# A change to a kernel

A Trainium2 kernel in Tile. Each change is traced through the code before it is run; then its result is given, and at the end why.

## The inputs

From the reference program:

~~~python
D_MODEL = 1024
BATCH = 1
SEQ = 1024
DEPTH = 2
CHUNK = 64
Q_BLOCK = 128
FOX_HEADS = 8
FOX_HEAD_DIM = 64
FOX_WIDTH = FOX_HEADS * FOX_HEAD_DIM
POOL_WINDOWS = (2, 4, 8, 16)
POOL_GROUPS = len(POOL_WINDOWS)
POOL_WIDTH = D_MODEL - FOX_WIDTH
POOL_GROUP_DIM = POOL_WIDTH // POOL_GROUPS
EVEN_IN_WIDTH = 3 * FOX_WIDTH + FOX_HEADS + POOL_WIDTH
LRU_WIDTH = D_MODEL
LRU_HEADS = 4
LRU_HEAD_DIM = LRU_WIDTH // LRU_HEADS
CONV_WIDTH = 4
LRU_C = 8.0
D_FF = -(-8 * D_MODEL // (3 * 256)) * 256
RMS_EPS = 1e-6
DEPTH_2 = 1
MLSTM_HEADS = 4
MLSTM_WIDTH = D_MODEL
MLSTM_HEAD_DIM = MLSTM_WIDTH // MLSTM_HEADS
MLSTM_CHUNK = 128
S5_WIDTH = D_MODEL // 2
S5_GROUP = 16
S5_GROUPS = S5_WIDTH // S5_GROUP
S5_STATE = 64
DT_MIN = 0.001
DT_MAX = 0.1
N_BRANCHES = 2
NORM_EPS = 1e-6
IN_TOTAL = 3 * MLSTM_WIDTH + 2 * MLSTM_HEADS + 2 * S5_WIDTH + N_BRANCHES * D_MODEL
_first_inputs = second_inputs
_narrow_inputs = second_inputs
_drawn_inputs = setup_inputs
def setup_inputs(seed=0):
    out = dict(first_inputs(seed))
    for name, value in second_inputs(seed + 1).items():
        if name != "x":
            out[name + "_2"] = value
    return out
def setup_inputs(seed=0):
    import zlib
    import numpy as np
    out = dict(_drawn_inputs(seed))
    spreads = {}
    factors = {'od_b_a': 22.238, 'od_b_x': 8.0, 'b_i_2': 3.681, 'b_glu_2': 2.885}
    for name, (base, spread) in spreads.items():
        noise = np.random.default_rng([zlib.crc32(name.encode()), seed]).standard_normal(out[name].shape)
        drawn = base * np.exp(spread * noise) if base else spread * noise
        out[name] = __import__('jax').numpy.asarray(drawn.astype(out[name].dtype))
    for name, factor in factors.items():
        out[name] = (out[name] * factor).astype(out[name].dtype)
    return out
~~~

## The kernel

This version passes the check below. Parts that the changes do not touch are left out, as marked.

~~~python
from contextlib import ExitStack
from itertools import chain
import numpy as np
import concourse.bass as bass
import concourse.tile as tile
from concourse import mybir
from concourse._compat import with_exitstack
from concourse.masks import make_identity
F32 = mybir.dt.float32
F32R = mybir.dt.float32r
I32 = mybir.dt.int32
BF16 = mybir.dt.bfloat16
# ... lines 13 to 17 left out
NT = 8
T = 512
# ... lines 20 to 22 left out
NEG = -1e30
GATE, UP, DOWN = 0, 22, 0
PI = 3.141592653589793
MAGIC = 12582912.0
def f(ap):
    return ap.bitcast(F32)
# ... lines 29 to 35 left out
class Weights:
# ... lines 37 to 44 left out
    def part(self, k0):
        return Weights(self.parts, self.q, self.k0 + k0)
class Model:
    def __init__(self, ctx, tc, io, slots=27, nt2=18):
        self.tc, self.nc, self.io = tc, tc.nc, io
# ... lines 50 to 66 left out
    bg = ()
# ... lines 68 to 79 left out
    def drain(self, g=None):
        if g is None:
            while self.bg:
                self.tick()
            return
        for _ in g:
            pass
        self.bg = [e for e in self.bg if e[0] is not g]
    def start(self, g, rate=1):
        self.bg = list(self.bg) + [[g, rate, 0]]
        return g
    def setup(self):
        pass
    def col(self, name, k, n=1):
        o = self.io["pvmap"][name] + k
        return self.pv[:, o:o + n]
    def _t(self, shape, dt, tag, bufs, name):
        return self.p.tile(list(shape), dt, tag=tag, bufs=bufs, name=name)
    def t4(self, name, shape=(128, 2, T), dt=F32R):
        return self._t(shape, dt, "t4", self.nslots, name)
    def t2(self, name, shape=(128, T), dt=F32):
        return self._t(shape, dt, "t2", self.nt2, name)
    def pair(self, name):
        return Pair(self.t2(name, dt=F32R), self.t2(name, dt=F32R))
    def small(self, name, shape, dt=F32, bufs=2):
        return self._t(shape, dt, name, bufs, name)
    def ps(self, name, shape=(128, T), dt=F32):
        return self.pp.tile(list(shape), dt, tag="ps", bufs=3, name=name)
# ... lines 108 to 135 left out
    def wquad(self, s0, s1, rest=False):
        G = self.nc.gpsimd
# ... lines 138 to 141 left out
        def split(n, raw):
            w[n] = Weights([self.wsplit(raw)], q)
# ... lines 144 to 150 left out
        with self.early(self.ahead):
            t4 = self.p.tile([128, 4, 128], F32, tag="ws1", bufs=1, name="ws1")[:, :q]
# ... lines 153 to 165 left out
    def mm3(self, ps, sp, xs, wk0=0, order=None, part=(0, None), bg=0):
# ... lines 167 to 175 left out
    def split(self, src, name, scale=1.0, dst=None, low=None):
        nc = self.nc
        t = dst if dst is not None else self.t4(name)
        nc.scalar.activation(t[:, 0], src, AF.Copy, scale=scale)
        if isinstance(scale, float) and scale == 1.0:
            (low or nc.vector).tensor_tensor(t[:, 1], src, f(t[:, 0]), ALU.subtract)
        else:
            nc.vector.scalar_tensor_tensor(t[:, 1], src, scale, f(t[:, 0]), ALU.mult, ALU.subtract)
        return t
# ... lines 185 to 191 left out
    def colsum(self, ss):
        pst = self.pn("sst")
        ss = ss if isinstance(ss, list) else [ss]
# ... lines 195 to 199 left out
    def rstd(self, ss, inv_n, eps=None, pool=False):
# ... lines 201 to 214 left out
        for _ in range(3):
# ... lines 216 to 224 left out
    def bcast(self, r):
        pb = self.pn("rb")
        for b in range(4):
            self.nc.tensor.transpose(pb[:, 128 * b:128 * b + 128], r[:, b:b + 1].to_broadcast([128, 128]), self.ident)
        return pb
    def norm_steps(self, h, gname, gi, out):
        nc = self.nc
        pb = self.bcast(self.r[h])
        for k in range(NT):
            t = self.t2("xt")
            nc.sync.dma_start(t, self.x[h][k])
            nc.vector.scalar_tensor_tensor(t, t, self.col(gname, gi * NT + k), pb, ALU.mult, ALU.mult)
            out.append(self.split(t, "xs", low=nc.vector if k % 2 else nc.gpsimd))
            yield
    def stats_steps(self, h):
        ss = None
        for k in range(NT):
            t = self.t2("xt")
            self.nc.sync.dma_start(t, self.x[h][k])
            ss = self.sumsq_step(ss, t)
            yield
        yield
        self.r[h] = self.rstd(ss, 1.0 / D)
# ... lines 248 to 257 left out
    def first_raw(self, ts, gname, gi):
        nc = self.nc
        out, ss = [], None
        for k in range(NT):
            g = self.col(gname, gi * NT + k)
            x = self.t4("xg")
            nc.scalar.activation(x[:, 0], ts[k], AF.Copy, scale=g)
            nc.vector.scalar_tensor_tensor(x[:, 1], ts[k], g, f(x[:, 0]), ALU.mult, ALU.subtract)
# ... lines 266 to 268 left out
            if ss is not None:
                (nc.vector if k % 2 else nc.gpsimd).tensor_tensor(q, q, ss, ALU.add)
            ss = q
        with self.early(300):
            rb = self.t2("rbs")
            nc.scalar.activation(rb, self.bcast(self.rstd(ss, 1.0 / D, pool=True)), AF.Copy)
        return out, rb
    def first_norm(self, ts, rb, gname, gi, out):
        nc = self.nc
        for k in range(NT):
            t = ts[k]
# ... lines 280 to 286 stand in the diff
            for k in range(NT):
                nc.sync.dma_start(pre[k], self.x[h][k])
        yield
        yield
        rs = self.rstd(ss, 1.0 / D)
        yield
        pb = self.bcast(rs)
        s2, new = None, dst or self.xres[h]
        for k in range(NT):
            mf = m[k // 2][:, k % 2]
            nc.vector.scalar_tensor_tensor(mf, mf, self.col(gname, gi * NT + k), pb, ALU.mult, ALU.mult)
            if last:
                t = pre[k]
# ... lines 300 to 306 stand in the diff
            yield
        self.x[h] = new
        if dst is None:
            yield
            self.r[h] = self.rstd(s2, 1.0 / D)
    def finish(self, *a, rate=1, **k):
        self.fin = self.start(self.finish_steps(*a, **k), rate)
    def finished(self):
        self.drain(self.fin)
    def proj_begin(self, w, xs, order, g, n=1):
        out = []
        for c in range(n):
            out.append((self.ps("po"), self.wtile(w[c])))
            for i in range(NT - 1):
                self.mm3(*out[c], xs, order=order, part=(i, i + 1))
                if i % n == 0:
                    next(g, None)
        self.drain(g)
        return out
    def proj_out(self, w, xs, order=None, begun=(), last=False):
        nc = self.nc
        m, ss = [], None
        for c in range(8):
            if c % 2 == 0:
                m.append(self.t4("m", dt=F32))
            mt = m[-1][:, c % 2]
            ps, sp = begun[c] if c < len(begun) else (self.ps("po"), self.wtile(w[c]))
            self.mm3(ps, sp, xs, order=order, part=(-1 if c < len(begun) else 0, None), bg=1)
            if last and c == 7:
                ss = [ss, self.sumsq_step(None, ps)]
            nc.scalar.activation(mt, ps, AF.Copy)
            if not (last and c == 7):
                ss = self.sumsq_step(ss, mt)
        return m, ss
    def sum_steps(self, load, q, B):
        nc = self.nc
        have = "b11" in B
        names = ("b11", "b21", "b22", "t1", "t2", "t3", "t4")
        for n in names:
            B.setdefault(n, [])
        for k in range(q):
# ... lines 348 to 352 left out
            nc.vector.tensor_tensor(t, b, a, ALU.subtract)
            if not have:
                B["b11"].append(self.split(a, "b11"))
            B["t1"].append(self.split(t, "st1"))
            nc.gpsimd.tensor_tensor(b, d, b, ALU.subtract)
            yield
            B["b22"].append(self.split(d, "b22", low=nc.gpsimd))
# ... lines 360 to 366 stand in the diff
            B["t4"].append(self.split(c, "st4", dst=self.pair("st4") if k == q - 1 else None))
            yield
    def prod(self, ps, w, xs, start, bg):
        nc = self.nc
        n = len(xs)
        for k in range(n):
            h, l = w.h(k), w.l(k)
            nc.tensor.matmul(ps, h, xs[k][:, 0], start=start and k == 0, stop=False, skip_group_check=not start)
            nc.tensor.matmul(ps, h, xs[k][:, 1], start=False, stop=False, skip_group_check=not start)
            nc.tensor.matmul(ps, l, xs[k][:, 0], start=False, stop=k == n - 1, skip_group_check=not start)
            self.tick(bg / n)
    def quad(self, w, B, sink, bank, m1=None, bg=0.3):
        nc = self.nc
        Y, Z, X = bank("qy"), bank("qz"), bank("qx")
        rest = m1 is not None
        cp = lambda o, i: nc.scalar.activation(o, i, AF.Copy)
        if not rest:
            self.prod(Y, w["a11"], B["b11"], True, bg)
            m1 = self.t2("qm1")
            cp(m1, Y)
        self.prod(Z, w["s1"], B["t1"], True, bg)
        v5 = self.t2("qv5")
        cp(v5, Z)
        self.prod(Y, w["s2"], B["t2"], rest, bg)
# ... lines 391 to 395 left out
        self.prod(Z, w["s4"], B["b22"], False, bg)
        sink(0, 1, Z, u2)
        self.prod(Y, w["s3"], B["t3"], False, bg)
# ... lines 399 to 405 left out
        if rest:
            self.prod(X, w["a22"], B["t4"], True, bg)
            sink(1, 0, X, u3)
        else:
            self.prod(X, w["a12"], B["b21"], True, bg)
            sink(0, 0, X, m1)
            self.prod(Y, w["a22"], B["t4"], False, bg)
            sink(1, 0, Y, None)
    def norm_keep(self, h, gname, gi, B, keep):
# ... lines 415 to 417 left out
        for k in range(NT):
            t = self.t2("xt")
            nc.sync.dma_start(t, self.x[h][k])
            nc.vector.scalar_tensor_tensor(t, t, self.col(gname, gi * NT + k), pb, ALU.mult, ALU.mult)
            nc.sync.dma_start(keep[k], t)
            B["b11" if k < NT // 2 else "b21"].append(self.split(t, "xs", low=nc.vector if k % 2 else nc.gpsimd))
            yield
    def ffn_sums(self, gname, gi, B, keep):
        nc = self.nc
        pb = self.bcast(self.r[1])
        def load(k, h):
            t = self.t2("xt")
            if h == 0:
                nc.sync.dma_start(t, keep[k])
            else:
                nc.sync.dma_start(t, self.x[h][k])
                nc.vector.scalar_tensor_tensor(t, t, self.col(gname, gi * NT + k), pb, ALU.mult, ALU.mult)
            return t
        yield from self.sum_steps(load, NT // 2, B)
    def ffn_first(self, l, j, B, st):
        nc, io = self.nc, self.io
        xs = B["b11"] + B["b21"]
        ps, w = [], []
# ... lines 441 to 452 stand in the diff
                nc.vector.scalar_tensor_tensor(th, th, 1.0, ps[0], ALU.add, ALU.mult)
        nc.vector.tensor_tensor(th, th, ps[1], ALU.mult)
        nc.sync.dma_start(self.hidd[0][j], th)
    def ffn_quad(self, l, j, B, rest):
        nc, io = self.nc, self.io
# ... lines 458 to 464 left out
        def gate(i, h, a, b):
            a = whole(a, b)
            t = g[i, h] = self.t2("th")
            nc.scalar.activation(t, a, AF.Tanh, scale=0.5)
# ... lines 469 to 479 left out
    def hid_steps(self, h, out):
        for j in range(FFT):
            t = self.t2("hl")
            self.nc.sync.dma_start(t, self.hidd[h][j])
            out.append(self.split(t, "hid", 0.5))
            yield
    def ffn_down(self, l, h, hid, n0=0):
        nc = self.nc
        m, ss = [], None
        for c in range(8):
            if c % 2 == 0:
                m.append(self.t4("m", dt=F32))
# ... lines 492 to 499 left out
                    nc.tensor.matmul(ps, h_, x[:, 1], start=False, stop=False)
                    nc.tensor.matmul(ps, l_, x[:, 0], start=False, stop=k0 + k == FFT - 1)
                    self.tick(1 / 8)
# ... lines 503 to 514 stand in the diff
        hid = [], []
        n = FFT // 2
        for j in range(F, n):
            self.ffn_quad(l, 2 * j, B, False)
        for j in range(F):
            if j == F - 1:
                nb = self.start(self.hid_steps(0, hid[0]), 3.0)
# ... lines 522 to 528 stand in the diff
        self.drain(nb)
        self.finish(0, m, ss, "ffn_post_g", l)
# ... lines 531 to 538 stand in the diff
            yield
    def log1p_exp(self, x, shape):
        nc = self.nc
        e = self.small("lpe", shape)
        nc.vector.scalar_tensor_tensor(e, x, -1.0, x, ALU.mult, ALU.max)
        nc.scalar.activation(e, e, AF.Exp, scale=-1.0)
        z = self.small("lpz", shape)
        nc.vector.tensor_scalar(z, e, 2.0, None, ALU.add)
        nc.vector.reciprocal(z, z)
# ... lines 548 to 557 left out
    def setup_l1(self):
        nc, c = self.nc, self.cp
        lam = self.col("od_lam", 0, NT)
# ... lines 561 to 570 left out
        nc.vector.tensor_scalar(self.hba, self.col("od_b_a", 0, NT), 0.5, None, ALU.mult)
        nc.vector.tensor_scalar(self.hbx, self.col("od_b_x", 0, NT), 0.5, None, ALU.mult)
        self.l1_halo = c.tile([128, NT, 3], F32, name="l1h")
        self.l1_carry = c.tile([128, NT], F32, name="l1c")
    def conv4(self, ps, wname, bname, k, halo, first, last, name):
        nc = self.nc
        w = lambda i: self.col(wname, i * NT + k)
        y = self.t2(name)
        nc.scalar.activation(y, ps, AF.Identity, scale=w(3), bias=self.col(bname, k))
# ... lines 580 to 584 left out
        if not last:
            nc.vector.tensor_copy(halo, ps[:, T - 3:])
        return y
    def gelu2(self, ps, name, shape=(128, T)):
# ... lines 589 to 593 left out
        nc.scalar.activation(t, t, AF.Tanh, scale=0.7978845608028654)
# ... lines 595 to 636 left out
        nc.scalar.activation(e, e, AF.Sqrt, scale=0.0625)
# ... lines 638 to 714 left out
    def forget(self, xs, h):
# ... lines 716 to 722 left out
        cs = self.t2("cs")
# ... lines 724 to 731 left out
    def attn_proj(self, xs, g, ws=None, rb=None):
        nc, io = self.nc, self.io
# ... lines 734 to 741 left out
        ps = unit(0, "pk")
# ... lines 743 to 753 left out
        ps = unit(1, "pq")
# ... lines 755 to 764 left out
        ps = unit(2, "pv")
# ... lines 766 to 784 left out
    def attn(self, g, h, qkv, KV, out):
# ... lines 786 to 802 left out
        def top(e, b):
            mx = mxs[e]
            for ch in range(h + 1):
# ... lines 806 to 810 left out
                else:
                    junk = self.small("junk", [128, T], BF16, bufs=1)
                    nc.vector.tensor_tensor_reduce(out=junk[:, :w], in0=pm[:, :w], in1=self.mt[:, T - w:], op0=ALU.add, op1=ALU.max,
                                                   scale=1.0, scalar=NEG, accum_out=mx[:, ch, b:b + 1])
# ... lines 815 to 829 left out
        for e in range(2):
# ... lines 831 to 837 left out
            for j in range(n):
                kt, v = KV[j // 4]
                kt, jj = kt[e], j % 4
                t0 = max(0, j - 4 * h) * 128
# ... lines 842 to 867 left out
        den = self.small("aden", [128, 8])
# ... lines 869 to 879 left out
    def pool_in(self, xs, h, g, w0=None, rb=None):
        nc, io = self.nc, self.io
        w = 2 << g
        ps = self.ps("pu")
# ... lines 884 to 903 left out
        def done():
# ... lines 905 to 921 left out
    def layer0(self, emit, side):
        nc, io = self.nc, self.io
# ... lines 924 to 932 left out
        xs = [[], []]
        nb = self.start(self.first_norm(ts, rb, "mix_pre_g", 0, xs[0]), 4)
        qkv = self.attn_proj(xg, 0, ws, rb)
        pl0 = self.pool_in(xg, 0, 0, ws[3], rb)()
        self.drain(nb)
# ... lines 938 to 941 left out
        for h in range(NH):
            y, pls = [None] * NT, [None if h else pl0] + [None] * 3
            for g in range(4):
                if g < 3:
                    self.drain(prev)
                KV = self.attn_load(g, h)
                self.drain(prev)
                prev = self.start(chain(self.forget(xs[0], 0), self.attn(g, h, qkv, KV, y)) if h + g == 0 else self.attn(g, h, qkv, KV, y), (self.TA + 12.0 * h) / (len(pools[h][g]) + (3 if g < 3 else 3 * h)))
                if (h, g) == (0, 1):
                    nb = self.start(self.stats_steps(1), 2)
                if (h, g) == (1, 1):
                    self.finished()
                last = None
                for i in pools[h][g]:
                    done = self.pool_in(xs[h], h, i)
                    if last:
                        pls[last[0]] = last[1]()
                    last = i, done
                if last and h:
                    pls[last[0]] = last[1]()
                if g < 3:
                    qkv = self.attn_proj(xs[h], g + 1)
                elif h == 0:
                    self.drain(nb)
                    po = self.pool_out(pls, y)
                    for _ in range(3):
                        next(po)
                    pls[last[0]] = last[1]()
                    self.drain(po)
                    begun = self.proj_begin(io["ev_out"], y, order, prev)
                    prev = ()
                    nb = self.start(self.norm_steps(1, "mix_pre_g", 0, xs[1]), 1.2)
                    emit(0, *self.proj_out(io["ev_out"], y, order, begun))
                    self.drain(nb)
                    fg = self.start(self.forget(xs[1], 1))
                    qkv = self.attn_proj(xs[1], 0)
                    self.drain(fg)
                else:
                    self.start(self.pool_out(pls, y), 2)
                    side()
                    self.drain()
                    emit(1, *self.proj_out(io["ev_out"], y, order))
    def setup_b2(self):
# ... lines 985 to 988 left out
        for t, n, w in ((self.hskip, "skip_a_2", 8), (self.hhg, "head_g_2", 8), (self.hbglu, "b_glu_2", 4)):
            nc.vector.tensor_scalar(t, self.col(n, 0, w), 0.5, None, ALU.mult)
        self.c_halo = c.tile([128, NT, 3], F32, name="c_halo")
        self.m_carry = c.tile([4, 1], F32, name="m_carry")
        self.ncol = c.tile([128, 4, 2, 2], F32, name="ncol")
        self.halfpi = c.tile([128, 1], F32, name="halfpi")
        nc.vector.memset(self.halfpi, PI / 2)
# ... lines 996 to 1001 stand in the diff
        self.s5r = [d([128, 2, 256], F32, name=f"s5r{g}") for g in range(16)]
        self.ubd = [d([128, 2, 4, 256], F32, name=f"ubd{k}") for k in range(4)]
        self.yd = [d([128, 4, 256], F32, name=f"yd{k}") for k in range(4)]
        self.oad = [d([128, NT, T], F32, name=f"oad{h}") for h in range(NH)]
        self.xres = [[d([128, T], F32, name=f"xres{h}_{k}") for k in range(NT)] for h in range(NH)]
        self.rho4 = c.tile([128, 16], F32, name="rho4")
    def exp_acc(self, x):
        nc = self.nc
        S = [128, 16]
        k, r, p = (self.small("sx" + s, S) for s in "krp")
        nc.vector.tensor_scalar(k, x, 1.4426950408889634, -150.0, ALU.mult, ALU.max)
        nc.vector.tensor_scalar(k, k, 130.0, MAGIC, ALU.min, ALU.add)
        nc.vector.tensor_scalar(k, k, MAGIC, None, ALU.subtract)
        nc.vector.scalar_tensor_tensor(r, k, -0.693359375, x, ALU.mult, ALU.add)
        nc.vector.scalar_tensor_tensor(r, k, 2.12194440e-4, r, ALU.mult, ALU.add)
        yield
        nc.vector.tensor_scalar(r, r, -1.0, 1.0, ALU.max, ALU.min)
        nc.vector.tensor_scalar(p, r, 1.0 / 5040, None, ALU.mult)
        for c in (1.0 / 720, 1.0 / 120, 1.0 / 24, 1.0 / 6, 0.5, 1.0):
            nc.vector.scalar_tensor_tensor(p, p, c, r, ALU.add, ALU.mult)
            if c == 1.0 / 24:
                yield
        yield
        nc.vector.tensor_scalar(k, k, 127.0, 0.0, ALU.add, ALU.max)
        nc.vector.tensor_scalar(k, k, 254.0, 8388608.0, ALU.min, ALU.mult)
        ki = self.small("sxi", S, I32)
        nc.vector.tensor_copy(ki, k)
        nc.vector.scalar_tensor_tensor(p, p, 1.0, ki.bitcast(F32), ALU.add, ALU.mult)
        return p
    def cmul(self, o, a, b, tmp, eng=None):
        e = eng or self.nc.vector
        e.tensor_tensor(tmp[0], a[0], b[0], ALU.mult)
        e.tensor_tensor(tmp[1], a[1], b[1], ALU.mult)
        e.tensor_tensor(tmp[0], tmp[0], tmp[1], ALU.subtract)
        e.tensor_tensor(tmp[1], a[0], b[1], ALU.mult)
        e.tensor_tensor(o[1], a[1], b[0], ALU.mult)
        e.tensor_tensor(o[1], o[1], tmp[1], ALU.add)
        e.tensor_copy(o[0], tmp[0])
    def s5_tables(self):
        nc, io = self.nc, self.io
# ... lines 1042 to 1051 stand in the diff
            G.memset(f(t), 0.0)
        zw, zb, ze = (zf[i // 2][:, i % 2].rearrange("p (c j g n) -> p c j g n", c=2, j=4, g=2) for i in range(3))
        zo = zr[0].rearrange("p c (l i g n) -> p c l i g n", l=2, i=4, g=2)
        zk = zr[1][:, 0].rearrange("p (l m) -> p l m", l=2)
        idrep = zf[1][:, 1, :32]
# ... lines 1057 to 1138 stand in the diff
            for j in range(3):
                self.cmul(w(j), (bc(a[3 - j][0], g0), bc(a[3 - j][1], g0)), w(3), tmp)
                yield
# ... lines 1142 to 1160 stand in the diff
                fl = lambda t: t.rearrange("p j g n -> p (j g n)")
                for c2 in range(2):
                    nc.tensor.transpose(pt[:, c2], fl(zw[:, c2]), self.ident)
                pk = self.pn("s5pk", [128, 128])
                nc.tensor.matmul(pk, fl(zb[:, 0]), fl(ze[:, 0]), start=True, stop=False)
                nc.tensor.matmul(pk, fl(zb[:, 1]), fl(ze[:, 1]), start=False, stop=True)
                yield
                wt = self.t2("s5wt", [128, 2, 2, 128], F32R)
                nc.scalar.activation(wt[:, :, 0], pt, AF.Copy)
                V.tensor_tensor(wt[:, :, 1], pt, f(wt[:, :, 0]), ALU.subtract)
                nc.sync.dma_start(self.s5w[gt], f(wt))
                kf = self.t2("s5kf", [128, 128])
                nc.scalar.activation(kf, pk, AF.Copy)
                V.scalar_tensor_tensor(kf[:, :32], idrep, self.col("s5_d", gt), kf[:, :32], ALU.mult, ALU.add)
                for j in range(4):
                    s = slice(32 * j, 32 * j + 32)
                    n = 128 - 32 * j
                    nc.scalar.activation(zk[s, 0, 32 * j:], kf[s, :n], AF.Copy)
# ... lines 1179 to 1204 stand in the diff
            for i, sp in enumerate(self.wpair(io["w2_in"], 12 + c)):
                ps = self.ps("pub")
                self.mm3(ps, sp, xs, bg=3)
                v = ps.rearrange("p (b j) -> p j b", j=4)
                u = self.t4("ub", [128, 2, 4, 128])
                nc.scalar.activation(u[:, 0], v, AF.Copy)
                nc.vector.tensor_tensor(u[:, 1], v, f(u[:, 0]), ALU.subtract)
                nc.sync.dma_start(self.ubd[2 * c + i][:, :, :, 128 * h:128 * h + 128], f(u))
                self.etick(3)
    def s5_main(self):
        nc = self.nc
        V, G = nc.vector, nc.gpsimd
        for gt in range(16):
            k, q = gt // 4, 32 * (gt % 4)
            UW = self.t4("s5UW", [128, 2, 512])
            U = UW[:, 0].rearrange("p (l b) -> p l b", l=2)
            W = UW[:, 1].rearrange("p (c l m) -> p c l m", c=2, l=2)
            RM = self.t4("s5RM", [128, 2, 2, 256], F32)
            R, m3 = RM[:, 0], RM[:, 1]
            with self.early(100):
# ... lines 1225 to 1227 left out
                nc.sync.dma_start(R, self.s5r[gt])
# ... lines 1229 to 1234 left out
            co = R[:, 0:1].to_broadcast([128, 2, 256])
            si = R[:, 1:2].to_broadcast([128, 2, 256])
            mp = self.t4("s5mp", [128, 2, 2, 256], F32)
# ... lines 1238 to 1241 left out
            V.tensor_tensor(m1[:, 1], m1[:, 1], m2[:, 0], ALU.subtract)
            rho = self.rho4[:, gt:gt + 1].to_broadcast([128, 256])
# ... lines 1244 to 1248 left out
            V.tensor_tensor(m3[:, 0], m3[:, 0], m2[:, 1], ALU.subtract)
            V.tensor_tensor(m3[:, 1], m3[:, 1], m2[:, 0], ALU.add)
            s = self.t4("s5s", [128, 2, 2, 256])
            G.memset(f(s[:, :, :, 0:1]), 0.0)
            nc.scalar.activation(s[:, :, 0, 1:], m3[:, :, :255], AF.Copy)
            V.tensor_tensor(s[:, :, 1, 1:], m3[:, :, :255], f(s[:, :, 0, 1:]), ALU.subtract)
            OK = self.t4("s5OK", [128, 2, 512])
# ... lines 1256 to 1277 left out
        V = nc.vector
# ... lines 1279 to 1319 left out
    def mconv(self, xs, h, hd):
        nc = self.nc
        c2, cs, us = [], [], []
# ... lines 1323 to 1336 left out
        return dict(c2=c2, cs=cs, us=us)
# ... lines 1338 to 1356 left out
    def mattn(self, h, hd, st):
        nc, io = self.nc, self.io
        V, G, mm = nc.vector, nc.gpsimd, nc.tensor.matmul
        ac, em = self.mg
        c2, cs, us = st["c2"], st["cs"], st["us"]
# ... lines 1362 to 1371 left out
        qs, qi, ks, qf, kf, vf = [], [], [], [], [], []
# ... lines 1373 to 1422 left out
        for j in range(4):
            t0 = 128 * j
# ... lines 1425 to 1468 left out
        hn, ss = [], None
        for d in range(2):
# ... lines 1471 to 1486 left out
            ss = self.sumsq_step(ss, t)
# ... lines 1488 to 1549 left out
    def merge(self, xs, h, zb, y, g1=()):
        nc, io = self.nc, self.io
        V = nc.vector
        yn, ys = y
        if h:
            self.drain()
# ... lines 1556 to 1591 left out
    def block2(self, xsA, norm, dst):
        io = self.io
        xs = [xsA, []]
# ... lines 1595 to 1600 left out
        nb = self.start(norm(xs[1]), 3.0)
        self.mz(xs[0], 0, st)
        self.drain(nb)
        self.s5_in(xs[1], 1)
        self.xs_store(xs[1], 1)
        self.drain(g)
        self.start(self.s5_main(), 2.2)
        a = b = ()
        for h in range(NH):
            for hd in range(4):
                units = 2 * ("o" not in st) + 2 * ("z" not in st) + 2 * (hd < 3 or h == 0) + 4 * (hd == 3 and h == 1)
                self.drain(a)
# ... lines 1613 to 1620 left out
                if hd == 3 and h == 0:
# ... lines 1622 to 1624 left out
                    self.drain(g)
# ... lines 1626 to 1632 left out
        xs[0] = self.xs_load(0)
        m, ss = self.proj_out(io["w2_o"], mg)
        self.finish(1, m, ss, "norm_post_g_2", 0, dst=dst(1))
# ... lines 1636 to 1638 left out
        m, ss = self.proj_out(io["w2_o"], mg, last=True)
        self.finished()
        self.finish(0, m, ss, "norm_post_g_2", 0, dst=dst(0), last=True)
        self.finished()
    def run(self, out):
        io = self.io
        xs = [None, None]
        part = lambda ap: lambda h: [ap[128 * k:128 * k + 128, h * T:h * T + T] for k in range(NT)]
        self.x, self.r = [part(io["x"])(h) for h in range(NH)], [None, None]
        B, keep = [{}, {}], [[self.dp.tile([128, T], F32, name=f"keep{l}_{k}") for k in range(NT)] for l in range(2)]
        self.hidd = [[self.dp.tile([128, T], F32, name=f"hidd{h}_{j}") for j in range(FFT)] for h in range(NH)]
        self.m1d = [self.dp.tile([128, T], F32, name=f"m1d{j}") for j in range(FFT)]
        def side():
            nb = self.start(self.norm_keep(0, "ffn_pre_g", 0, B[0], keep[0]))
            self.tick(1)
            self.drain(nb)
            self.ffn_first(0, 0, B[0], None)
        def hook(gname, gi):
            def steps():
                xs[0] = []
# ... lines 1659 to 1666 stand in the diff
            for hd in range(4):
                if hd or not h:
                    self.odd_conv(xs[h], h, hd, st)
                    self.odd_gate(xs[h], hd, st)
                if h == 0 and hd == 1:
                    self.finished()
                    xs[1] = []
                    nb = self.start(self.norm_steps(1, "mix_pre_g", 1, xs[1]))
                self.odd_rec(h, hd, st, y[h])
            if h == 0:
                self.drain(nb)
                st = {}
                self.odd_conv(xs[1], 1, 0, st)
                self.odd_gate(xs[1], 0, st)
# ... lines 1681 to 1690 stand in the diff
def tile_model(ctx: ExitStack, tc: tile.TileContext, io, out):
    net = Model(ctx, tc, io)
    net.setup_l0()
# ... lines 1694 to 1703 left out
def _layout(i):
# ... lines 1705 to 1707 left out
    V = [(n, a[n]) for n in ("mix_pre_g", "mix_post_g", "ffn_pre_g", "ffn_post_g", "ev_pool_scale", "od_conv_w", "od_conv_b", "od_b_a", "od_b_x", "od_lam",
         "norm_pre_g_2", "conv_w_2", "conv_b_2", "head_g_2", "skip_a_2", "b_glu_2", "norm_post_g_2")]
# ... lines 1710 to 1713 left out
    cols = {"s5_lr": sl(a["lam_re_2"][0]), "s5_li": sl(a["lam_im_2"][0]), "s5_ld": sl(np.repeat(a["log_dt_2"][0][:, None], 64, 1)),
# ... lines 1715 to 1723 left out
    o["od_in"] = _blocks(a["od_w_in"][0]); o["od_out"] = _blocks(a["od_w_out"][0])
# ... lines 1725 to 1731 left out
def kernel(**inputs):
    import concourse.bacc as _bacc
    from concourse.bass_utils import run_bass_kernel_spmd as _run
# ... lines 1735 to 1737 left out
    arrays, io = {}, {"pvmap": pvmap}
    for name, a in lay.items():
        arrays[f"in_{name}_dram"] = a
        io[name] = nc.dram_tensor(f"in_{name}_dram", a.shape, mybir.dt.from_np(a.dtype), kind="ExternalInput").ap()
# ... lines 1742 to 1746 left out
~~~

## The check

Each version is built for the chip and then run in the instruction-level simulator with its race detector on. The run must end, and the outputs must be finite and agree with the reference within bounds. A version can fail by a data race, a semaphore race, a deadlock, NaN or inf, wrong values, a read of memory that it has not written, or a refusal by the build. The simulator fills memory that was never written with NaN and refuses most reads of bytes that still belong to an earlier tile. Tile gives a tile its slot at its first write; tiles of one tag take their slots in the order in which the code first writes them, while other ready work may be reordered; a deadlock over slots is found when the kernel is built. The race detector takes semaphore waits and drains, with what follows from them, as order. Queue order serves between TensorE's matmuls and transposes, except in the row-tile case below; on another engine it does not order a compute instruction's write after an earlier compute instruction's read, whatever the distance. It also counts as data races, when nothing orders them, two engines on one PSUM bank and 32-partition quadrant, reads included; two matmuls from different row tiles of one tiling mode into one bank and quadrant; and two Pool instructions in which different Q7 cores both read or both write the same 16 partitions, the cores being counted from each operand's start partition. A wait on an engine's compute instruction covers its earlier compute instructions. Most reads of SBUF or PSUM bytes last written under another tensor's name are refused, padding included.

## Change 1, to the kernel above

~~~diff
--- before.py
+++ after.py
@@ -280,7 +280,7 @@
             nc.vector.scalar_tensor_tensor(t, t, self.col(gname, gi * NT + k), rb, ALU.mult, ALU.mult)
             out.append(self.split(t, "xs", low=nc.vector if k % 2 else nc.gpsimd))
             yield
-    def finish_steps(self, h, m, ss, gname, gi, dst=None, last=False):
+    def finish_steps(self, h, m, ss, gname, gi, dst=None, last=False, pool=False):
         nc = self.nc
         if last:
             pre = [self.t2("xl") for _ in range(NT)]
@@ -300,7 +300,7 @@
             else:
                 t = self.t2("xt")
                 nc.sync.dma_start(t, self.x[h][k])
-            (nc.gpsimd if last and k % 2 == 0 else nc.vector).tensor_tensor(t, t, mf, ALU.add)
+            (nc.gpsimd if (last or pool) and k % 2 == 0 else nc.vector).tensor_tensor(t, t, mf, ALU.add)
             nc.sync.dma_start(new[k], t)
             if dst is None:
                 s2 = self.sumsq_step(s2, t)
@@ -360,7 +360,7 @@
             nc.vector.tensor_tensor(d, d, t, ALU.subtract)
             B["t2"].append(self.split(d, "st2"))
             yield
-            B["t3"].append(self.split(b, "st3"))
+            B["t3"].append(self.split(b, "st3", low=nc.gpsimd if k % 2 else None))
             if not have:
                 B["b21"].append(self.split(c, "b21"))
             nc.gpsimd.tensor_tensor(c, c, d, ALU.subtract)
@@ -441,12 +441,12 @@
         for i, a in enumerate((io["wg"], io["wu"])):
             w.append(self.wtile(a[l, j]))
             ps.append(self.ps("pf"))
-            self.prod(ps[i], w[i], xs[:4], True, 0.5)
+            self.prod(ps[i], w[i], xs[:4], True, 1)
             m1 = self.t2("m1")
             nc.scalar.activation(m1, ps[i], AF.Copy)
             nc.sync.dma_start(self.m1d[j + i], m1)
         for i in range(2):
-            self.prod(ps[i], w[i].part(4), xs[4:], False, 0.5)
+            self.prod(ps[i], w[i].part(4), xs[4:], False, 1)
             if i == 0:
                 th = self.t2("th")
                 nc.scalar.activation(th, ps[0], AF.Tanh, scale=0.5)
@@ -503,12 +503,12 @@
             nc.scalar.activation(mt, ps, AF.Copy)
             ss = self.sumsq_step(ss, mt)
         return m, ss
-    def ffn(self, l, B, keep, pre, hook, F, done=0, beside=()):
+    def ffn(self, l, B, keep, pre, hook, beside, F, done=0):
         self.ahead = 90
         for j in range(done, F):
             if j == done + 3:
                 self.finished()
-                nb = self.start(self.ffn_sums(*pre, B, keep), 1.0)
+                nb = self.start(self.ffn_sums(*pre, B, keep), 1.25)
             self.ffn_first(l, 2 * j, B, None)
         self.drain(nb)
         self.ahead = 150
@@ -522,7 +522,7 @@
             self.ffn_quad(l, 2 * j, B, True)
         self.drain(nb)
         self.ahead = 90
-        bg = self.start(beside, 2.0) if beside else None
+        bg = self.start(*beside)
         m, ss = self.ffn_down(l, 0, hid[0])
         hid[0].clear()
         nb = self.start(self.hid_steps(1, hid[1]), 3.0)
@@ -531,8 +531,7 @@
         nb = self.start(chain(self.after(self.fin), hook()), 1.0)
         m, ss = self.ffn_down(l, 1, hid[1])
         self.drain(nb)
-        if bg:
-            self.drain(bg)
+        self.drain(bg)
         self.finish(1, m, ss, "ffn_post_g", l)
     def after(self, g):
         while any(e[0] is g for e in self.bg):
@@ -996,6 +995,7 @@
         d = self.dp.tile
         self.mrow = [d([4, 2, T], F32, name=f"mrow{h}") for h in range(NH)]
         self.cst = [d([128, 2, 2, 256], F32, name=f"cst{i}") for i in range(4)]
+        self.s5c = [d([128, 32, 16], F32, name=f"s5c{i}") for i in range(2)]
         self.s5w = [d([128, 2, 2, 128], F32, name=f"s5w{g}") for g in range(16)]
         self.s5o = [d([128, 2, 2, 128], F32, name=f"s5o{g}") for g in range(16)]
         self.s5k = [d([128, 2, 128], F32, name=f"s5k{g}") for g in range(16)]
@@ -1042,10 +1042,109 @@
         S = [128, 16]
         V, G = nc.vector, nc.gpsimd
         big = [self.t2("s5c", [128, 32, 16]) for _ in range(2)]
-        used = [0]
+        for t in big:
+            G.memset(t, 0.0)
+        self.s5n = {}
         def sm(n):
-            used[0] += 1
-            return big[(used[0] - 1) // 32][:, (used[0] - 1) % 32]
+            i = self.s5n[n] = len(self.s5n)
+            return big[i // 32][:, i % 32]
+        lr, li, ld = (self.col(n, 0, 16) for n in ("s5_lr", "s5_li", "s5_ld"))
+        dt = yield from self.exp_acc(ld)
+        t0, t1 = sm("t0"), sm("t1")
+        V.tensor_tensor(t0, lr, dt, ALU.mult)
+        yield
+        mag = yield from self.exp_acc(t0)
+        yield
+        ang = sm("ang")
+        V.tensor_tensor(ang, li, dt, ALU.mult)
+        V.tensor_scalar(t0, ang, 1.0 / (2 * PI), MAGIC, ALU.mult, ALU.add)
+        V.tensor_scalar(t0, t0, MAGIC, None, ALU.subtract)
+        for k in (6.28125, 1.935307173e-3, 1.0e-11):
+            V.scalar_tensor_tensor(ang, t0, -k, ang, ALU.mult, ALU.add)
+        yield
+        V.tensor_scalar(ang, ang, -PI, PI, ALU.max, ALU.min)
+        cs, sn = sm("cs"), sm("sn")
+        nc.scalar.activation(sn, ang, AF.Sin)
+        V.scalar_tensor_tensor(t1, ang, -1.0, ang, ALU.mult, ALU.max)
+        nc.scalar.activation(cs, t1, AF.Sin, scale=-1.0, bias=self.halfpi)
+        a = [(None, None)] + [(sm(f"ar{i}"), sm(f"ai{i}")) for i in range(1, 5)]
+        yield
+        V.tensor_tensor(a[1][0], mag, cs, ALU.mult)
+        V.tensor_tensor(a[1][1], mag, sn, ALU.mult)
+        tmp = (t0, t1)
+        self.cmul(a[2], a[1], a[1], tmp)
+        yield
+        self.cmul(a[3], a[2], a[1], tmp)
+        yield
+        self.cmul(a[4], a[2], a[2], tmp)
+        yield
+        V.tensor_tensor(t0, mag, mag, ALU.mult)
+        V.tensor_tensor(self.rho4, t0, t0, ALU.mult)
+        E = [(sm(f"er{k}"), sm(f"ei{k}")) for k in range(8)]
+        cur = (cs, sn)
+        for k in range(-2, 8):
+            o = E[max(k, 0)]
+            if k > -2:
+                self.cmul(o, cur, cur, tmp)
+            else:
+                continue
+            yield
+            V.tensor_tensor(t0, o[0], o[0], ALU.mult)
+            V.tensor_tensor(t1, o[1], o[1], ALU.mult)
+            V.tensor_tensor(t0, t0, t1, ALU.add)
+            V.tensor_scalar(t0, t0, -0.5, 1.5, ALU.mult, ALU.add)
+            V.tensor_tensor(o[0], o[0], t0, ALU.mult)
+            V.tensor_tensor(o[1], o[1], t0, ALU.mult)
+            cur = o
+            yield
+        qr, qi, den, nr = sm("qr"), sm("qi"), sm("den"), sm("nr")
+        V.tensor_tensor(t0, lr, lr, ALU.mult)
+        V.tensor_tensor(t1, li, li, ALU.mult)
+        V.tensor_tensor(den, t0, t1, ALU.add)
+        V.reciprocal(den, den)
+        V.tensor_scalar(nr, a[1][0], -1.0, None, ALU.add)
+        yield
+        V.tensor_tensor(t0, nr, lr, ALU.mult)
+        V.tensor_tensor(t1, a[1][1], li, ALU.mult)
+        V.tensor_tensor(t0, t0, t1, ALU.add)
+        V.tensor_tensor(qr, t0, den, ALU.mult)
+        V.tensor_tensor(t0, a[1][1], lr, ALU.mult)
+        V.tensor_tensor(t1, nr, li, ALU.mult)
+        V.tensor_tensor(t0, t0, t1, ALU.subtract)
+        V.tensor_tensor(qi, t0, den, ALU.mult)
+        yield
+        for g0 in range(0, 16, 2):
+            R = self.t4("s5R", [128, 2, 2, 256], F32)
+            G.memset(R[:, :, 0, 0:1], 1.0)
+            G.memset(R[:, :, 1, 0:1], 0.0)
+            tp = self.t2("s5rt", [128, 2, 2, 128])
+            for k in range(8):
+                n = 1 << k
+                er, ei = (E[k][i][:, g0:g0 + 2].unsqueeze(2).to_broadcast([128, 2, n]) for i in range(2))
+                s, d = slice(0, n), slice(n, 2 * n)
+                tm = (tp[:, 0, :, :n], tp[:, 1, :, :n])
+                G.tensor_tensor(tm[0], R[:, :, 0, s], er, ALU.mult)
+                G.tensor_tensor(tm[1], R[:, :, 1, s], ei, ALU.mult)
+                G.tensor_tensor(R[:, :, 0, d], tm[0], tm[1], ALU.subtract)
+                G.tensor_tensor(tm[0], R[:, :, 0, s], ei, ALU.mult)
+                G.tensor_tensor(tm[1], R[:, :, 1, s], er, ALU.mult)
+                G.tensor_tensor(R[:, :, 1, d], tm[0], tm[1], ALU.add)
+                if k > 2:
+                    yield
+            for i in range(2):
+                nc.sync.dma_start(self.s5r[g0 + i], R[:, i])
+            yield
+        for t, d in zip(big, self.s5c):
+            nc.sync.dma_start(d, t)
+    def s5_tables2(self):
+        nc, io = self.nc, self.io
+        V, G = nc.vector, nc.gpsimd
+        big = [self.t2("s5c", [128, 32, 16]) for _ in range(2)]
+        for t, d in zip(big, self.s5c):
+            nc.sync.dma_start(t, d)
+        at = lambda n: big[self.s5n[n] // 32][:, self.s5n[n] % 32]
+        a = [None] + [(at(f"ar{i}"), at(f"ai{i}")) for i in range(1, 5)]
+        qr, qi = at("qr"), at("qi")
         zf = [self.t2("s5zf", [128, 2, 256]) for _ in range(2)]
         zr = [self.t2("s5zr", [128, 2, 256], F32R) for _ in range(2)]
         for t in zf + zr:
@@ -1057,82 +1156,17 @@
         V.tensor_tensor(idrep, self.ident[:, 0:32], self.ident[:, 32:64], ALU.add)
         V.tensor_tensor(idrep, idrep, self.ident[:, 64:96], ALU.add)
         V.tensor_tensor(idrep, idrep, self.ident[:, 96:128], ALU.add)
-        lr, li, ld = (self.col(n, 0, 16) for n in ("s5_lr", "s5_li", "s5_ld"))
-        dt = yield from self.exp_acc(ld)
-        t0, t1 = sm("t0"), sm("t1")
-        V.tensor_tensor(t0, lr, dt, ALU.mult)
-        yield
-        mag = yield from self.exp_acc(t0)
-        yield
-        ang = sm("ang")
-        V.tensor_tensor(ang, li, dt, ALU.mult)
-        V.tensor_scalar(t0, ang, 1.0 / (2 * PI), MAGIC, ALU.mult, ALU.add)
-        V.tensor_scalar(t0, t0, MAGIC, None, ALU.subtract)
-        for k in (6.28125, 1.935307173e-3, 1.0e-11):
-            V.scalar_tensor_tensor(ang, t0, -k, ang, ALU.mult, ALU.add)
-        yield
-        V.tensor_scalar(ang, ang, -PI, PI, ALU.max, ALU.min)
-        cs, sn = sm("cs"), sm("sn")
-        nc.scalar.activation(sn, ang, AF.Sin)
-        V.scalar_tensor_tensor(t1, ang, -1.0, ang, ALU.mult, ALU.max)
-        nc.scalar.activation(cs, t1, AF.Sin, scale=-1.0, bias=self.halfpi)
-        a = [(None, None)] + [(sm(f"ar{i}"), sm(f"ai{i}")) for i in range(1, 5)]
-        yield
-        V.tensor_tensor(a[1][0], mag, cs, ALU.mult)
-        V.tensor_tensor(a[1][1], mag, sn, ALU.mult)
-        tmp = (t0, t1)
-        self.cmul(a[2], a[1], a[1], tmp)
-        yield
-        self.cmul(a[3], a[2], a[1], tmp)
-        yield
-        self.cmul(a[4], a[2], a[2], tmp)
-        yield
-        V.tensor_tensor(t0, mag, mag, ALU.mult)
-        V.tensor_tensor(self.rho4, t0, t0, ALU.mult)
-        E = [(sm(f"er{k}"), sm(f"ei{k}")) for k in range(8)]
-        cur = (cs, sn)
-        for k in range(-2, 8):
-            o = E[max(k, 0)]
-            if k > -2:
-                self.cmul(o, cur, cur, tmp)
-            else:
-                continue
-            yield
-            V.tensor_tensor(t0, o[0], o[0], ALU.mult)
-            V.tensor_tensor(t1, o[1], o[1], ALU.mult)
-            V.tensor_tensor(t0, t0, t1, ALU.add)
-            V.tensor_scalar(t0, t0, -0.5, 1.5, ALU.mult, ALU.add)
-            V.tensor_tensor(o[0], o[0], t0, ALU.mult)
-            V.tensor_tensor(o[1], o[1], t0, ALU.mult)
-            cur = o
-            yield
-        qr, qi, den, nr = sm("qr"), sm("qi"), sm("den"), sm("nr")
-        V.tensor_tensor(t0, lr, lr, ALU.mult)
-        V.tensor_tensor(t1, li, li, ALU.mult)
-        V.tensor_tensor(den, t0, t1, ALU.add)
-        V.reciprocal(den, den)
-        V.tensor_scalar(nr, a[1][0], -1.0, None, ALU.add)
-        yield
-        V.tensor_tensor(t0, nr, lr, ALU.mult)
-        V.tensor_tensor(t1, a[1][1], li, ALU.mult)
-        V.tensor_tensor(t0, t0, t1, ALU.add)
-        V.tensor_tensor(qr, t0, den, ALU.mult)
-        V.tensor_tensor(t0, a[1][1], lr, ALU.mult)
-        V.tensor_tensor(t1, nr, li, ALU.mult)
-        V.tensor_tensor(t0, t0, t1, ALU.subtract)
-        V.tensor_tensor(qi, t0, den, ALU.mult)
-        yield
-        GT = 2
+        GT = 4
         bc = lambda t, g0: t[:, g0:g0 + GT].unsqueeze(2).to_broadcast([128, GT, 16])
         for g0 in range(0, 16, GT):
             B = self.t2("s5B", [128, 4, GT, 16])
             nc.sync.dma_start(B, io["s5_bc"][:, :, g0:g0 + GT])
             W = self.t2("s5W", [128, 2, GT, 4, 16])
-            X = self.t2("s5E", [128, 2, GT, 5, 16])
+            X = [self.t2("s5E", [128, GT, 5, 16]) for _ in range(2)]
             tp = self.t2("s5tp", [128, 2, GT, 16])
             tmp = (tp[:, 0], tp[:, 1])
             w = lambda j: (W[:, 0, :, j], W[:, 1, :, j])
-            x = lambda d: (X[:, 0, :, d], X[:, 1, :, d])
+            x = lambda d: (X[0][:, :, d], X[1][:, :, d])
             self.cmul(w(3), (bc(qr, g0), bc(qi, g0)), (B[:, 0], B[:, 1]), tmp)
             V.tensor_copy(x(0)[0], B[:, 2])
             V.tensor_copy(x(0)[1], B[:, 3])
@@ -1142,19 +1176,20 @@
             for d in range(1, 5):
                 self.cmul(x(d), (bc(a[d][0], g0), bc(a[d][1], g0)), x(0), tmp)
                 yield
-            V.tensor_scalar(X[:, 1], X[:, 1], -1.0, None, ALU.mult)
+            V.tensor_scalar(X[1], X[1], -1.0, None, ALU.mult)
             for gi in range(GT):
                 gt = g0 + gi
                 halves = ((0, slice(0, 64)), (1, slice(64, 128)))
                 for r, s in halves:
-                    nc.scalar.activation(zo[s, :, 0, :, r], X[s, :, gi, 1:5], AF.Copy)
+                    for c2 in range(2):
+                        nc.scalar.activation(zo[s, c2, 0, :, r], X[c2][s, gi, 1:5], AF.Copy)
+                        V.tensor_copy(ze[s, c2, :, r], X[c2][s, gi, 0:4])
                     V.tensor_copy(zw[s, :, :, r], W[s, :, gi])
                     V.tensor_copy(zb[s, :, :, r], W[s, :, gi, 3:4].to_broadcast([64, 2, 4, 16]))
-                    V.tensor_copy(ze[s, :, :, r], X[s, :, gi, 0:4])
                 yield
                 for r, s in halves:
                     for c2 in range(2):
-                        V.tensor_tensor(zo[s, c2, 1, :, r], X[s, c2, gi, 1:5], f(zo[s, c2, 0, :, r]), ALU.subtract)
+                        V.tensor_tensor(zo[s, c2, 1, :, r], X[c2][s, gi, 1:5], f(zo[s, c2, 0, :, r]), ALU.subtract)
                 nc.sync.dma_start(self.s5o[gt], f(zo).rearrange("p c l i g n -> p c l (i g n)"))
                 yield
                 pt = self.pn("s5pt", [128, 2, 128])
@@ -1179,26 +1214,6 @@
                     V.tensor_tensor(zk[s, 1, 32 * j:], kf[s, :n], f(zk[s, 0, 32 * j:]), ALU.subtract)
                 nc.sync.dma_start(self.s5k[gt], f(zk))
                 yield
-        for g0 in range(16):
-            R = self.t2("s5R", [128, 1, 2, 256])
-            G.memset(R[:, :, 0, 0:1], 1.0)
-            G.memset(R[:, :, 1, 0:1], 0.0)
-            tp = self.t2("s5rt", [128, 2, 1, 128])
-            for k in range(8):
-                n = 1 << k
-                er, ei = (E[k][i][:, g0:g0 + 1].unsqueeze(2).to_broadcast([128, 1, n]) for i in range(2))
-                s, d = slice(0, n), slice(n, 2 * n)
-                tm = (tp[:, 0, :, :n], tp[:, 1, :, :n])
-                G.tensor_tensor(tm[0], R[:, :, 0, s], er, ALU.mult)
-                G.tensor_tensor(tm[1], R[:, :, 1, s], ei, ALU.mult)
-                G.tensor_tensor(R[:, :, 0, d], tm[0], tm[1], ALU.subtract)
-                G.tensor_tensor(tm[0], R[:, :, 0, s], ei, ALU.mult)
-                G.tensor_tensor(tm[1], R[:, :, 1, s], er, ALU.mult)
-                G.tensor_tensor(R[:, :, 1, d], tm[0], tm[1], ALU.add)
-                if k > 2:
-                    yield
-            nc.sync.dma_start(self.s5r[g0], R[:, 0])
-            yield
     def s5_in(self, xs, h):
         nc, io = self.nc, self.io
         for c in range(2):
@@ -1659,8 +1674,8 @@
                 yield from self.norm_steps(0, gname, gi, xs[0])
             return steps
         self.ahead = 90
-        self.layer0(lambda h, *m: self.finish(h, *m, "mix_post_g", 0), side)
-        self.ffn(0, B[0], keep[0], ("ffn_pre_g", 0), hook("mix_pre_g", 1), 6, 1, self.s5_tables())
+        self.layer0(lambda h, *m: self.finish(h, *m, "mix_post_g", 0, rate=1 + 0.25 * h, pool=h == 1), side)
+        self.ffn(0, B[0], keep[0], ("ffn_pre_g", 0), hook("mix_pre_g", 1), (self.s5_tables(), 3.2), 7, 1)
         self.ahead = 90
         y, st = [[], []], {}
         for h in range(NH):
@@ -1681,10 +1696,10 @@
             else:
                 self.finished()
                 nb = self.start(self.norm_keep(0, "ffn_pre_g", 1, B[1], keep[1]), 1.2)
-            self.finish(h, *self.proj_out(io["od_out"], y[h]), "mix_post_g", 1, rate=0.5 if h == 0 else 1)
+            self.finish(h, *self.proj_out(io["od_out"], y[h]), "mix_post_g", 1, rate=0.5 if h == 0 else 1.25, pool=h == 1)
         self.drain(nb)
         self.ahead = 90
-        self.ffn(1, B[1], keep[1], ("ffn_pre_g", 1), hook("norm_pre_g_2", 0), 6)
+        self.ffn(1, B[1], keep[1], ("ffn_pre_g", 1), hook("norm_pre_g_2", 0), (self.s5_tables2(), 2.6), 7)
         self.ahead = 90
         self.block2(xs[0], lambda o: self.norm_steps(1, "norm_pre_g_2", 0, o), part(out))
 @with_exitstack
~~~

### Trace

1. The hunks, in order.
- `finish_steps` gains `pool`; the residual add on even k moves to GpSimd (tile `t`, tag t2, and `mf`, a slice of a t4 tile).
- `sum_steps`: the low half of the `st3` split goes to GpSimd on odd k.
- `ffn_first`: tick rate 0.5 to 1 in both `prod` calls.
- `ffn`: new argument order, `beside` is a (generator, rate) pair, rate 1.25 for `ffn_sums`, `self.drain(bg)` unconditional.
- `setup_b2`: two DRAM tiles `s5c`, [128, 32, 16] fp32.
- `s5_tables`: memsets `big`, names slots in `s5n`, computes the scalars, builds R two groups at a time in a t4 tile, stores `big` to `s5c`.
- `s5_tables2`: reloads `big`, GT 2 to 4, X becomes two t2 tiles, the copies into `zo` and `ze` go per c2.
- The old R loop is removed.
- `run`: F 6 to 7, finish rates, `pool=h == 1`, `s5_tables2` beside ffn 1.

2. GpSimd add in `finish_steps`. `t` is a t2 tile filled by `nc.sync.dma_start(t, self.x[h][k])`, and `mf = m[k // 2][:, k % 2]` is t4 in SBUF. The Trainium skill, page "GPSIMD Engine Reference", gives this engine no PSUM access; `pb` is read only by the Vector instruction, so the operands are legal. All three operands cover partitions 0 to 127 from partition 0, so core k touches partitions 16k to 16k+15, as in the neighbouring Pool instructions printed. `sumsq_step` is left out.

3. `st3` split. For odd k, `split` issues `gpsimd.tensor_tensor(t[:, 1], b, f(t[:, 0]), subtract)`. `b` was last written by `nc.gpsimd.tensor_tensor(b, d, b, ...)`, full partitions, and `t[:, 0]` by ScalarE. Both lie in SBUF, and the float32r output on GpSimd is the form `low=nc.gpsimd` produces for `b22`. For even k `low=None` selects Vector.

4. Arguments. The first call maps `beside=(s5_tables(), 3.2)`, F=7, done=1; the second has F=7, done=0. `self.start(*beside)` takes g and rate and returns g. `drain(bg)` on an exhausted generator loops zero times and filters `self.bg`.

5. F=7. D_FF = ceil(8192/768)·256 = 11·256 = 2816, so 22 tiles, n = 11. `ffn_first` runs j = done..6, with index 2j up to 12, writing `m1d[12]`, `m1d[13]` and `hidd[0][12]`; the `m1d` and `hidd` lists have FFT entries. `ffn_quad(False)` runs j = 7..10 and `ffn_quad(True)` j = 0..6, so all 11 pairs are covered. `nb` starts at j = 4 (layer 0) and j = 3 (layer 1), both below 7. `hid_steps(0)` starts at j = 6, the last rest trip, and reads `hidd[0][0..21]` in order at rate 3.0. Could it reach an entry that this trip writes? The trip holds index 12 now, where it held 10, so that entry is reached two steps later than before. The body of `ffn_quad` is left out.

6. Faster rates. With rate 1 in `prod`, ffn_first ticks 4 units a call. `ffn_sums` starts only after `self.finished()`, so `self.r[1]` is set at its first step. `side()` calls `ffn_first(0, 0, ...)` after `drain(nb)`; whatever of `pool_out` remains is ticked there and closed by `self.drain()`. Rates alter trace order between generators and so the t2 and t4 slot pressure; `tick` is left out and the totals cannot be formed.

7. Slot names. t0, t1, ang, cs, sn take 0..4; ar1..ai4 take 5..12; er0..ei7 take 13..28; qr, qi, den take 29..31; nr takes 32, which is `big[1][:, 0]`. In `i = self.s5n[n] = len(self.s5n)` the length is evaluated before the insertion, so t0 gets 0. Would the final `dma_start(d, t)` read unwritten bytes of `big[1]`, slots 1..31? `G.memset(t, 0.0)` writes both tiles whole first, which closes it. A tile holds 32·16·4 = 2048 bytes a partition, the size of a [128, 512] fp32 t2 tile.

8. Moved scalar block. The text matches the removed lines one for one. `mag` is the tile `p` of the second `exp_acc` (tag with bufs 2, two allocations), and `dt` is the first; `ang = li·dt` still reads a live tile. `rho4` is written here and read in `s5_main`, in block2.

9. R loop. R is [128, 2, 2, 256] fp32, 4096 bytes, equal to a t4 slot (2·512·4). `tp` is 2·2·128·4 = 2048 bytes. At g0 = 0, k = 0, n = 1: column 0 is memset for both groups, column 1 is written. At k = 4, columns 0..15 give 16..31; at k = 7, columns 0..127 give 128..255, with `tp[..., :128]` in range. `er` is columns g0..g0+1 broadcast to [128, 2, n], matching `R[:, :, 0, s]`. At g0 = 14 the stores are `s5r[14]` and `s5r[15]`, each `R[:, i]` of [128, 2, 256]. All 16 tiles are written in full.

10. t4 slots, a new demand. `nslots` is 27. During `ffn_down`, `hid[0]` holds 22 t4 tiles at the start, `m` grows to 4, and R adds 1: 27 at the peak if nothing is released. R is released after its own two stores, which depend only on GpSimd work on E and a t2 slot. During the second `ffn_down`, `m` of half 0, `hid[1]`, new `m` and the hook's 8 `xs` compete. The R loop has 8·6 = 48 yields after about 35, so about 83 steps at rate 3.2 need 26 units. One `ffn_down` ticks 1/8 per k, 8·22/8 = 22 units if the printed tick is the only one, so the last two or three R tiles fall at the start of half 1. There `hid[0]` is fully read and m(0) holds 4: hid[1] 22, m(0) 4, R 1 is 27, and the new `m` tile is first written after chunk 0, needing a release of R or of m(0) from `finish_steps`, neither of which needs a t4 slot. No cycle shows in the printed lines, though the margin is zero.

11. `s5_tables2`. ffn 0 ends with `self.drain(bg)`, so `s5n` is filled and both `s5c` stores are traced before the generator's first step in ffn 1. The reload writes each new `big` tile whole under its own name. B is 4·4·16·4 = 1024 bytes, W 2·4·4·16·4 = 2048, each X 4·5·16·4 = 1280, tp 512: all fit t2. g0 = 0, 4, 8, 12 gives gt 0..15. `x(d)` parts are [128, 4, 16], matching `bc`. x(0) is copied from `B[:, 2]`, `B[:, 3]` and x(1..4) come from `cmul`, so `X[1]` is full before the negation. `zo[s, c2, 0, :, r]`, `ze[s, c2, :, r]` and `X[c2][s, gi, 1:5]` are all [64, 4, 16] on the same partitions, start 0 or 64. Live t2 tiles: big 2, zf 2, zr 2, B, W, X 2, tp, wt, kf, 13 of 18, one more than the old first phase; B is free after the `cmul` into w(3) and the copies.

12. Consumers. `s5w`, `s5o`, `s5k` are now written in ffn 1, and `self.drain(bg)` precedes `block2`. The removed R loop carried no manual waits.

13. Weighing. No certain fault appears. A slot deadlock at build is possible, since t4 reaches 27 of 27 and t2 has five spare slots beside the hook and finish; an unseen ordering effect of the new rates ranks below it. The riskiest new access is the whole-tile store of `big[1]`, closed by `G.memset(t, 0.0)`. The forecast is a pass.

Verdict before the run: it passes the check (chance of passing: 66 in 100).

### Result

The version passed the check. It also gave the right result on a Trainium2 chip.

## Why change 1 passed

A near version read memory that it had not written, or went out of bounds:

~~~text
RuntimeError: Attempt to read data for sbuf tensor s5c_8442 (id: 1337) accessed memory that's potentially conflicting with
  - th_8222 (line 97, id: 1280)
~~~

From that version to this one:

~~~diff
--- before.py
+++ after.py
@@ -1043,4 +1043,6 @@
         V, G = nc.vector, nc.gpsimd
         big = [self.t2("s5c", [128, 32, 16]) for _ in range(2)]
+        for t in big:
+            G.memset(t, 0.0)
         self.s5n = {}
         def sm(n):
~~~

The most fragile new access is the store at the end of `s5_tables`, `for t, d in zip(big, self.s5c): nc.sync.dma_start(d, t)`, which reads both tiles whole.

`sm` hands out 33 slots: 5 + 8 + 16 + 4. Slots 0..31 fill `big[0]`. Only `nr`, slot 32, lands in `big[1]`, so 31 of its 32 columns get no compute write. The kernel before the change had the same partly written tile, but it read only the slices that `sm` handed out and never stored the tile whole.

`G.memset(t, 0.0)` writes all 2048 bytes a partition of each tile under the name `s5c` first. The near version lacks exactly these two lines. Its message shows a read of SBUF tensor `s5c_8442` over bytes that may still belong to `th_8222`. `th` tiles come from `self.t2("th")` and share the t2 slots, so this is an earlier tenant of the slot. The message names neither the instruction nor which tile; of the printed reads of an `s5c` tile, only the store of `big[1]` takes in bytes not written before.

The deciding rule is the check's, and the message applies it: most reads of SBUF or PSUM bytes last written under another tensor's name are refused. `s5_tables2` uses only `ar`, `ai`, `qr` and `qi`, all in `big[0]`, so the stale bytes would likely be unused on the chip (not run).

The trace in hindsight. Step 7 decided it: `nr` alone in `big[1]`, the whole-tile store, and `G.memset(t, 0.0)` closing it. The near version's message confirms that risk.

Steps 2, 5 and 6 rested on left-out lines (`sumsq_step`, `ffn_quad`, `tick`). Step 10 assumed that the printed `self.tick(1 / 8)` is the only tick in `ffn_down`, and that `slots=27` sets `nslots`; its "margin is zero" is therefore an estimate.

The successful build settles the slot-deadlock doubt for t4 and t2. The pass settles the ordering doubts over the new rates and F=7, including `hid_steps` reading what the last rest trip writes.

To carry over. When a change adds a DMA that copies a whole pool tile previously used only in slices, count the slices written and check that every byte is written under that tile's name before the copy.
